# A change to a kernel

A Trainium2 kernel in raw Bass. Each change is traced through the code before it is run; then its result is given, and at the end why.

## The inputs

From the reference program:

~~~python
D_MODEL = 1024
BATCH = 1
SEQ = 512
DEPTH = 1
DEC_BATCH = 8
DEC_SEQ = 1
PAST_LEN = 1024
PAGE_SIZE = 128
ATTN_WIDTH = D_MODEL // 2
MLSTM_WIDTH = D_MODEL - ATTN_WIDTH
A_HEAD_DIM = 64
A_HEADS = ATTN_WIDTH // A_HEAD_DIM
M_HEADS = 4
M_HEAD_DIM = MLSTM_WIDTH // M_HEADS
MOBA_BLOCK = 256
MOBA_TOPK = 3
Q_CHUNK = 64
MLSTM_CHUNK = 64
D_FF = 4 * D_MODEL
RMS_EPS = 1e-6
NEG_INF = float('-inf')
OFF_QA = 0
OFF_KA = ATTN_WIDTH
OFF_VA = 2 * ATTN_WIDTH
OFF_QM = 3 * ATTN_WIDTH
OFF_KM = OFF_QM + MLSTM_WIDTH
OFF_VM = OFF_QM + 2 * MLSTM_WIDTH
OFF_OM = OFF_QM + 3 * MLSTM_WIDTH
OFF_G = OFF_QM + 4 * MLSTM_WIDTH
IN_WIDTH = OFF_G + 2 * M_HEADS
kernel_name = 'hymba_moba_mlstm_step'
_drawn_inputs = setup_inputs
def setup_inputs(seed: int = 0) -> dict:
    key = jax.random.key(seed)
    ks = jax.random.split(key, 20)
    f32 = jnp.float32
    n_pages = PAST_LEN // PAGE_SIZE
    n_phys = (DEC_BATCH * n_pages * 5) // 4
    nrm = jax.random.normal
    x_prompt = nrm(ks[0], (BATCH, SEQ, D_MODEL), f32)
    x_sample = nrm(ks[1], (DEC_BATCH, DEC_SEQ, D_MODEL), f32)
    cache_k = nrm(ks[2], (DEPTH, n_phys, PAGE_SIZE, A_HEADS, A_HEAD_DIM), f32)
    cache_v = nrm(ks[3], (DEPTH, n_phys, PAGE_SIZE, A_HEADS, A_HEAD_DIM), f32)
    page_table = jax.random.permutation(ks[4], n_phys)[:DEC_BATCH * n_pages].reshape(DEC_BATCH, n_pages).astype(jnp.int32)
    state_C = 2.0 * nrm(ks[5], (DEPTH, DEC_BATCH, M_HEADS, M_HEAD_DIM, M_HEAD_DIM), f32)
    state_n = 2.0 * nrm(ks[6], (DEPTH, DEC_BATCH, M_HEADS, M_HEAD_DIM), f32)
    state_m = nrm(ks[7], (DEPTH, DEC_BATCH, M_HEADS), f32)
    ln1_w = 1.0 + 0.05 * nrm(ks[8], (DEPTH, D_MODEL), f32)
    w_in = nrm(ks[9], (DEPTH, D_MODEL, IN_WIDTH), f32) * D_MODEL ** -0.5
    b_i = 0.1 * nrm(ks[10], (DEPTH, M_HEADS), f32)
    b_f = 3.0 + 0.5 * nrm(ks[11], (DEPTH, M_HEADS), f32)
    b_gates = jnp.concatenate([b_i, b_f], axis=-1)
    mlstm_norm_w = 1.0 + 0.05 * nrm(ks[12], (DEPTH, MLSTM_WIDTH), f32)
    w_out = nrm(ks[13], (DEPTH, ATTN_WIDTH + MLSTM_WIDTH, D_MODEL), f32) * D_MODEL ** -0.5
    ln2_w = 1.0 + 0.05 * nrm(ks[14], (DEPTH, D_MODEL), f32)
    w_up = nrm(ks[15], (DEPTH, D_MODEL, D_FF), f32) * D_MODEL ** -0.5
    w_down = nrm(ks[16], (DEPTH, D_FF, D_MODEL), f32) * D_FF ** -0.5
    lnf_w = 1.0 + 0.05 * nrm(ks[17], (D_MODEL,), f32)
    return {'x_prompt': x_prompt, 'x_sample': x_sample, 'cache_k': cache_k, 'cache_v': cache_v,
            'page_table': page_table, 'state_C': state_C, 'state_n': state_n, 'state_m': state_m,
            'ln1_w': ln1_w, 'w_in': w_in, 'b_gates': b_gates, 'mlstm_norm_w': mlstm_norm_w,
            'w_out': w_out, 'ln2_w': ln2_w, 'w_up': w_up, 'w_down': w_down, 'lnf_w': lnf_w}
def setup_inputs(seed=0):
    import zlib
    import numpy as np
    out = dict(_drawn_inputs(seed))
    spreads = {}
    factors = {'mlstm_norm_w': 2.926}
    for name, (base, spread) in spreads.items():
        noise = np.random.default_rng([zlib.crc32(name.encode()), seed]).standard_normal(out[name].shape)
        drawn = base * np.exp(spread * noise) if base else spread * noise
        out[name] = __import__('jax').numpy.asarray(drawn.astype(out[name].dtype))
    for name, factor in factors.items():
        out[name] = (out[name] * factor).astype(out[name].dtype)
    return out
~~~

## The kernel

This version passes the check below. Parts that the changes do not touch are left out, as marked.

~~~python
from contextlib import ExitStack
import concourse.bass as bass
from concourse import mybir
ALU = mybir.AluOpType
ACT = mybir.ActivationFunctionType
AX = mybir.AxisListType
F32 = mybir.dt.float32
F32R = mybir.dt.float32r
I32 = mybir.dt.int32
P = 128
D = 1024
KT = D // P
SEQ = 512
NT = SEQ // P
NS = 8
TOK = SEQ + NS
HALF = TOK // 2
AH, AD = 8, 64
MH, MD = 4, 128
PAGES, PAGE = 8, 128
AW = AH * AD
EPS = 1e-6
MASKED = -1e30
ASCALE = AD ** -0.5
MSCALE = MD ** -0.5
QA, KA, VA, QM, KM, VM, OM = (4 * i for i in range(7))
GATE_COL = 28 * P
IN_ORDER = [c + t for c in (QA, QM, KM, VM, KA, VA, OM) for t in range(4)]
N_IN, N_OUT = 28, 8
G_OUT = N_IN
G_MLP = N_IN + N_OUT
QUARTERS = 4
N_MAIN = G_MLP + 16 * QUARTERS
WSLOTS = 4
AHEAD = 3
DVE_LO = 28
MIX_ORDER = (4, 5, 6, 7, 0, 1, 2, 3)
LOW = 32
BASE = 16512
def z_ready(c):
    return 2 * (IN_ORDER.index(c) + 1)
def plan():
    tasks = [[] for _ in range(G_MLP)]
    def at(g, *names):
        tasks[g] += names
# ... lines 46 to 50 left out
    def scores(g, n=2):
        for _ in range(n):
            at(g, ("score", *divmod(chunks[0], 4)))
            chunks[0] += 1
    chunks = [0]
    for g in range(6, 17):
        if g in (8, 10, 12, 14, 16):
            at(g, ("qb", (g - 4) // 2))
        scores(g, 2 if g < 16 else 0)
    at(16, ("sm_prep",), ("vs_tok",), ("tok", VM, 0), ("tok", VM, 1), ("sm_c", 0), ("sm_c", 1))
    scores(16)
    at(17, ("sm_r", 0), ("sm_r", 1), ("sm_c", 2), ("tok", VM, 2), ("tok", VM, 3), ("sm_c", 3), ("sm_r", 2),
       ("tok", KM, 0), ("tok", KM, 1))
    scores(17)
    at(18, ("qb", 7), ("sm_r", 3), ("sm_c", 4), ("tok", KM, 2))
    scores(18, 1)
    at(18, ("ml_m", 0), ("tok", KM, 3), ("sm_c", 5), ("sm_r", 4), ("ml_k", 0))
    scores(18, 1)
    at(18, ("ml_m", 1))
# ... lines 70 to 75 left out
    scores(20, 1)
    at(20, ("ml_o", 1), ("ml_t", 0))
    scores(20, 1)
    at(20, ("ml_m", 3))
    at(21, ("ml_k", 3), ("ml_n", 1), ("tok", KA, 0))
    scores(21, 1)
    at(21, ("ml_o", 2), ("tok", KA, 1), ("ml_t", 1))
    scores(21, 1)
    at(21, ("sm_den",))
    at(22, ("ml_n", 2), ("ml_o", 3), ("tok", KA, 2), ("tok", KA, 3), ("ml_t", 2), ("ml_kw", 0))
    at(23, ("ml_mc", 0), ("ml_n", 3), ("gate",), ("ml_kw", 1), ("sm_out",))
    at(24, ("ml_mc", 1), ("ml_t", 3), ("ks_tok",), ("tok", VA, 0), ("tok", VA, 1), ("tok", VA, 2), ("mx_t",), ("ml_kw", 2),
       ("tok", VA, 3), ("own",), ("sm_end",), ("om", 0, 0))
    at(25, ("ml_mc", 2), ("mx_b",), ("att_s", 0), ("va_s",), ("ml_kw", 3))
    at(26, ("ml_mc", 3), ("p_sum",), ("att_s", 1), ("zsum",), ("att_d", 0), ("om", 0, 1))
    at(27, ("v_hi", 0, 0), ("v_hi", 0, 1))
    for h in range(AH):
        if h > 0:
            at(27, ("att_d", h))
            if h + 1 < AH:
                at(27, ("att_s", h + 1))
        at(27, ("v_lo", h), ("att_t", h))
        if h < 6:
            at(27, ("om", (h + 2) // 2, (h + 2) % 2))
        if h == AH - 1:
            at(27, ("mix", 0), ("mix", 1))
        at(27, ("pv", h))
        if h == 0:
            at(27, ("weights", N_IN - 1))
        if h + 1 < NS:
            at(27, ("v_hi", h + 1, 0))
        at(27, ("att_o", h))
        if h + 1 < NS:
            at(27, ("v_hi", h + 1, 1))
        at(27, ("pv_sum", h))
    at(27, ("pv_tok",), ("mix", 2), ("mix", 3), ("pv_end",))
    for n in range(4, KT):
        at(27, ("mix", n))
    for j in range(KT):
        at(G_OUT + j // 2, ("xt", j))
    at(G_OUT, ("xt_s",))
    for j in range(KT):
        at(min(G_OUT + j + 1, G_MLP - 1), ("x2", j))
    scratch = {
        "gates": 2, "gcols": 1, "qs_tok": 1, "qb": 1, "vs_tok": 1, "tok": 1, "sm_prep": 2, "sm_c": 1,
        "sm_r": 1, "ml_m": 1, "ml_k": 3,
        "ml_o": 2, "ml_t": 1, "ml_mc": 1, "sm_den": 1, "sm_out": 2, "ks_tok": 1, "gate": 1, "mx_t": 1,
        "own": 1, "va_s": 1, "mx_b": 1, "zsum": 1, "att_s": 3, "att_t": 3, "att_o": 1,
        "pv_end": 1, "xt": 1, "xt_s": 1,
    }
    jobs = {}
    def job(*key):
        jobs[key] = len(jobs)
# ... lines 129 to 146 left out
TASKS, JOBS = plan()
def build(nc, x_prompt, x_sample, cache_k, cache_v, page_table, state_C, state_n, state_m, ln1_w, w_in,
# ... lines 149 to 152 left out
    with ctx:
        ctx.enter_context(nc.allow_non_contiguous_dma(reason="a few hundred elements of gates and states"))
        end = [BASE]
        def place(name, shape, dt=F32, at=None):
            size = 4
            for n in shape[1:]:
                size *= n
            off = end[0] if at is None else at
            t = nc.alloc_sbuf_tensor_at(name, shape, dt, offset=off)
            if at is None:
                end[0] = off + (size + 31) // 32 * 32
            return t, off
        raw, _ = place("raw", [P, 2, KT, 2 * P])
        w_hi, _ = place("w_hi", [P, WSLOTS, KT, P], F32R)
        w_lo, _ = place("w_lo", [P, WSLOTS, KT, P], F32R)
        act_hi, act_hi_at = place("act_hi", [P, KT, TOK], F32R)
        act_lo, act_lo_at = place("act_lo", [P, KT, TOK], F32R)
        v_hi, _ = place("v_hi", [P, PAGES, TOK], F32R, at=act_hi_at)
        v_lo, _ = place("v_lo", [P, PAGES, TOK], F32R, at=act_lo_at)
        y_out, _ = place("y_out", [P, NT + 1, D], at=act_hi_at)
        y_junk, _ = place("y_junk", [P, 512], at=act_hi_at + 4 * (NT + 1) * D)
        zT, z_at = place("zT", [P, N_IN, TOK])
        h_hi, _ = place("h_hi", [P, KT, TOK], F32R, at=z_at)
        h_lo, _ = place("h_lo", [P, KT, TOK], F32R, at=z_at + 4 * KT * TOK)
        tail_at = z_at + 4 * 2 * KT * TOK
        relu, _ = place("relu", [P, 2, TOK], at=tail_at)
        relu2, _ = place("relu2", [P, 2, TOK], at=tail_at + 4 * 2 * TOK)
        rstd2, _ = place("rstd2", [P, TOK], at=tail_at + 4 * 4 * TOK)
        mix_hi, _ = place("mix_hi", [P, KT, TOK], F32R, at=z_at + 4 * KM * TOK)
        mix_lo_att, _ = place("mix_lo_att", [P, 4, TOK], F32R, at=z_at + 4 * OM * TOK)
        mix_lo_ml, _ = place("mix_lo_ml", [P, 4, TOK], F32R, at=z_at + 4 * KA * TOK)
        x_sq, _ = place("x_sq", [P, 2, TOK], at=z_at + 4 * VA * TOK)
        sq_sum, _ = place("sq_sum", [P, TOK], at=z_at + 4 * (VA + 2) * TOK)
        km_tok, _ = place("km_tok", [P, NT, AW], at=z_at + 4 * VM * TOK)
        om_at = z_at + 4 * OM * TOK
        qs_split, _ = place("qs_split", [LOW + NS, AW], F32R, at=om_at)
        vs_split, _ = place("vs_split", [LOW + NS, AW], F32R, at=om_at + 4 * AW)
        k_stage, _ = place("k_stage", [P, 2, AW], at=om_at + 8 * AW)
        xT, x_at = place("xT", [P, KT, TOK])
        rows, _ = place("rows", [4, 6, TOK], at=x_at)
        att = 1280
        mA, _ = place("mA", [P, 2, att], at=x_at)
        m_h0, _ = place("m_h0", [P, NT, MD], at=x_at + 8 * att)
        m_kw, _ = place("m_kw", [P, NT, MD], at=x_at + 8 * att + 2048)
        sm_at = x_at + 8 * att + 4096
        sm_b, _ = place("sm_b", [P, MH, 3, NS], at=sm_at)
        sm_kw, _ = place("sm_kw", [P, MH, NS], at=sm_at + 384)
        sm_n, _ = place("sm_n", [P, NS, MH], at=sm_at + 512)
        sm_q, _ = place("sm_q", [P, NS, MH], at=sm_at + 640)
        sm_h, _ = place("sm_h", [P, NS, MH], at=sm_at + 768)
        sm_t, _ = place("sm_t", [P, NS, MH], at=sm_at + 896)
        n_rows, _ = place("n_rows", [NS * MH, MD], at=sm_at + 1024)
        n_new_rows, _ = place("n_new_rows", [NS * MH, MD], at=sm_at + 1536)
        pr, _ = place("pr", [P, 2, att], at=x_at)
        pT, _ = place("pT", [P, att], at=x_at + 8 * att)
        kv, kv_at = place("kv", [P, PAGES, AW])
        x_tok, _ = place("x_tok", [P, NT, D], at=kv_at)
        x_tok2, _ = place("x_tok2", [P, NT, D], at=kv_at)
        prod, prod_at = place("prod", [P, 2, 2 * AW])
        x_s, _ = place("x_s", [NS, D], at=prod_at)
        x_s2, _ = place("x_s2", [NS, D], at=prod_at)
        C_stage, _ = place("C_stage", [P, MH, MD], at=prod_at + 2048)
        S_split, _ = place("S_split", [P, NS, PAGES, 2 * AH], F32R, at=prod_at)
        junk, _ = place("junk", [P, D], at=x_at)
        lnf_b, _ = place("lnf_b", [P, D], at=prod_at + 4096)
        t_at = prod_at + 4096
        gate, _ = place("gate", [P, NS, 4, AH], at=t_at)
        gate_min, _ = place("gate_min", [P, NS, AH], at=t_at + 1024)
        taken, _ = place("taken", [P, NS, AH], at=t_at + 1280)
        page_max, _ = place("page_max", [P, NS, AH], at=t_at + 1536)
        own, _ = place("own", [P, NS, AH], at=t_at + 1792)
        smax, _ = place("smax", [P, NS, AH], at=t_at + 2048)
        own_p, _ = place("own_p", [P, NS, AH], at=t_at + 2304)
        zrec, _ = place("zrec", [P, NS, AH], at=t_at + 2560)
        own_prod, _ = place("own_prod", [P, 4, NS], at=t_at + 3072)
        mx_col, _ = place("mx_col", [NS * AH, 1], at=t_at + 3200)
        v_tok, v_at = place("v_tok", [P, NT, AW])
        m_h1, _ = place("m_h1", [P, NT, MD], at=v_at)
        m_hs = m_h0, m_h1
        vm_tok, vm_at = place("vm_tok", [P, NT, MH, MD + 1])
        wg_hi, _ = place("wg_hi", [P, KT, P], F32R, at=vm_at)
        wg_lo, _ = place("wg_lo", [P, KT, P], F32R, at=vm_at + 4 * D)
        p_norm, _ = place("p_norm", [P, 2, NT, P], at=vm_at)
        pv_masked, _ = place("pv_masked", [2 * AH, 2, AW], at=vm_at + 8 * AW)
        cs_at = z_at + 4 * VA * TOK
        Cs, _ = place("Cs", [P, 4, MH, MD], at=cs_at)
        par_rows, _ = place("par_rows", [KT + MH, P], at=cs_at)
        ln1_rows, _ = place("ln1_rows", [KT, P], at=cs_at + 2048)
        wg_raw, _ = place("wg_raw", [P, KT, 8], at=cs_at + 512)
        xn_s, _ = place("xn_s", [P, KT, NS], at=cs_at + 768)
        S, _ = place("S", [P, NS, PAGES, AH])
        Qb, qb_at = place("Qb", [P, 2, AW])
        pv_tok, _ = place("pv_tok", [NS, AW], at=qb_at)
        pick, _ = place("pick", [2 * AH, 2 * NS - 1])
        own_head, _ = place("own_head", [2 * AH, AH])
        M_split, _ = place("M_split", [LOW + MH, SEQ], F32R)
        both, _ = place("both", [LOW + NS, NS], F32R)
        ident, _ = place("ident", [P, P])
        causal, _ = place("causal", [P, P])
        ones, _ = place("ones", [P, 1])
        even, _ = place("even", [P, 2])
        par, _ = place("par", [P, 20])
        ss, _ = place("ss", [P, 8])
        rs, _ = place("rs", [P, 8])
        power, _ = place("power", [P, 1])
        rstd1, _ = place("rstd1", [P, TOK])
        g_col, _ = place("g_col", [P, 2, NT, MH])
        MS, _ = place("MS", [P, MH])
        w_end, _ = place("w_end", [P, MH, NT])
        m_den, _ = place("m_den", [P, NT])
        m_ss, _ = place("m_ss", [P, NT])
        m_rs, _ = place("m_rs", [P, NT])
        m_s, _ = place("m_s", [4, NS])
        y_ss, _ = place("y_ss", [P, NT + 1, 2])
        y_ms, _ = place("y_ms", [P, NT + 1])
        nc_col, _ = place("nc_col", [P, MH])
        rmax, _ = place("rmax", [P, 2, NT])
        nmax, _ = place("nmax", [P, 2, NT])
        rsum, _ = place("rsum", [P, 2, NT])
        rrec, _ = place("rrec", [P, 2, NT])
        bias_i, _ = place("bias_i", [4, 1])
        bias_f, _ = place("bias_f", [4, 1])
        m0_row, _ = place("m0_row", [4, NS])
        s_rows, _ = place("s_rows", [4, 3, NS])
        pt, _ = place("pt", [1, NS * PAGES], I32)
        assert end[0] <= nc.sbuf_usable_end, (end[0], nc.sbuf_usable_end)
        acc = ctx.enter_context(nc.psum_tensor("acc", [P, 4, 512], F32))
        scr = ctx.enter_context(nc.psum_tensor("scr", [P, 4, 512], F32))
        def sem(name):
            return ctx.enter_context(nc.semaphore(name))
# ... lines 283 to 309 left out
        s_ident_ok = sem("ident_ok")
        s_causal_ok = sem("causal_ok")
        s_wg_zero = sem("wg_zero")
# ... lines 313 to 345 left out
        s_sm_pow = sem("sm_pow")
        s_sm_end = sem("sm_end")
        s_ml_tri = sem("ml_tri")
        s_ml_ms = sem("ml_ms")
        s_ml_pow = sem("ml_pow")
        s_ml_hr = sem("ml_hr")
        s_ml_wend = sem("ml_wend")
        s_ml_kw = sem("ml_kw")
        s_att_nmax = sem("att_nmax")
        s_norm_ok = sem("norm_ok")
        s_own_head = sem("own_head")
        s_qs_hi = sem("qs_hi")
        s_vs_hi = sem("vs_hi")
        s_pv_used = sem("pv_used")
        s_pv_masked = sem("pv_masked")
        s_v_hi = sem("v_hi")
        s_v_lo_a = sem("v_lo_a")
        s_v_lo_b = sem("v_lo_b")
        s_p_hi = sem("p_hi")
        s_p_lo = sem("p_lo")
        s_pv_sum = sem("pv_sum")
        s_pv_tok = sem("pv_tok")
        s_om_exp = sem("om_exp")
        s_gated = sem("gated")
        s_mix_hi = sem("mix_hi")
# ... lines 371 to 388 left out
        s_act_chain = sem("act_chain")
        s_pool_chain = sem("pool_chain")
        scr_free = [sem(f"scr_free{i}") for i in range(4)]
        kv_in = [sem(f"kv_in{i}") for i in range(PAGES)]
# ... lines 393 to 397 left out
        def bank(*key):
            return scr[:, JOBS[key] % 4, :]
        def open_job(pe, *key):
            n = JOBS[key]
            if n >= 4:
                pe.wait_ge(scr_free[n % 4], n // 4)
            return scr[:, n % 4, :]
        def full(eng, *key):
            eng.wait_ge(s_scr_full, JOBS[key] + 1)
            return bank(*key)
        def free(ins, *key):
            ins.then_inc(scr_free[JOBS[key] % 4], 1)
        def evacuated(eng, *key):
            n = JOBS[key]
            eng.wait_ge(scr_free[n % 4], n // 4 + 1)
        def value_split(eng, b, j):
            n = j // 2
            if n < 2:
                eng.wait_ge(s_v_lo_a, 2 * b + n + 1)
            else:
                eng.wait_ge(s_v_lo_b, 2 * b + n - 1)
        block = ctx.enter_context(nc.Block())
        A_COL = [0, 512, 896, 1152]
        P_COL = [0, 128, 384, 768]
        def tiles(t):
            return [t[:, k, :] for k in range(t.shape[1])]
        Y_FIRST = {12: (0, 1), 13: (2, 3), 14: (NT,)}
# ... lines 425 to 431 left out
            def unit(r, src, first=True):
                if r >= 2:
                    sp.wait_ge(s_w_lo_ok, 2 * (r - 1))
                sp.dma_start(raw[:, r % 2, :, :], src.rearrange("(k p) n -> p k n", p=P))\
                  .then_inc(raw_in[r % 2], 16)
            def in_unit(r):
                c = IN_ORDER[2 * r] * P
                unit(r, w_in[0, :, c:c + 2 * P])
            def pages(cache, b, step):
                for j in range(PAGES):
                    page = sp.value_load(pt[0:1, b * PAGES + j:b * PAGES + j + 1], min_val=0, max_val=n_phys - 1)
                    if 1 <= step <= NS:
                        sp.wait_ge(s_kmul_ok, 4 * (step - 1) + j // 2 + 1)
                    elif step > NS:
                        value_split(sp, b - 1, j)
                    src = cache[0, bass.ds(page, 1), :, :, :].rearrange("o p h d -> p (o h d)")
                    sp.dma_start(kv[:, j, :], src).then_inc(kv_in[j], 16)
# ... lines 449 to 480 left out
            def mlp(i):
                for u in range(8):
                    r = 18 + 8 * i + u
                    sp.wait_ge(s_w_lo_ok, 2 * (r - 1))
                    if u < 4:
                        src = w_up[0, :, bass.ds(i * D + u * 2 * P, 2 * P)]
                    else:
                        src = w_down[0, bass.ds(i * D, D), (u - 4) * 2 * P:(u - 3) * 2 * P]
                    sp.dma_start(raw[:, u % 2, :, :], src.rearrange("(k p) n -> p k n", p=P))\
                      .then_inc(raw_in[u % 2], 16)
# ... lines 491 to 501 left out
        def _(pe):
            def main(g, slot, side, parts, k_ready=None, order=range(KT), between=None, first_half=None):
                hi, lo = parts
                pe.wait_ge(s_w_lo_ok, g + 1)
                def three(half, n, k):
                    cols = slice(half * HALF, (half + 1) * HALF)
                    out = acc[:, 2 * side + half, 0:HALF]
                    pe.matmul(out, w_hi[:, slot, k, :], hi[k][:, cols], start=(n == 0), stop=False)
                    pe.matmul(out, w_hi[:, slot, k, :], lo[k][:, cols], start=False, stop=False)
                    mm = pe.matmul(out, w_lo[:, slot, k, :], hi[k][:, cols], start=False, stop=(n == KT - 1))
                    if n == KT - 1:
                        mm.then_inc(s_half_done, 1)
                def bank_free(half):
                    if not isinstance(g, int) or g >= 2:
                        pe.wait_ge(s_acc_evac, 2 * (g - 2) + half + 1)
# ... lines 517 to 531 left out
            def done(mm):
                mm.then_inc(s_scr_full, 1)
            def to_tok(key, tiles, cols, n):
                out = open_job(pe, *key)
                for t in range(4):
                    mm = pe.transpose(out[0:n, t * P:(t + 1) * P], zT[:, tiles + t, cols], ident[:, :])
                done(mm)
            def every(col, n=P):
                return col.to_broadcast([n, P])
            pe.wait_ge(s_ident_ok, 4)
            for i in range(NT):
                pe.wait_ge(x_in[i], 16)
                if i == 2:
                    out = open_job(pe, "param", 0)
                    pe.wait_ge(s_ln1_in, 16)
                    pe.transpose(out[:, 0:KT], ln1_rows[:, :], ident[0:KT, 0:KT])
                    pe.wait_ge(x_in[NT], 16)
                    for j in range(KT):
                        mm = pe.transpose(out[:, 32 + j * NS:32 + (j + 1) * NS], x_s[:, j * P:(j + 1) * P],
                                          ident[0:NS, 0:NS])
                    done(mm)
                for j in range(KT):
                    if j == 7 and i < 2:
                        continue
                    out = acc[:, j, :] if j < 4 else bank("xn", j)
                    if j == 7 and i == 2:
                        open_job(pe, "xn", j)
# ... lines 559 to 564 left out
            def task(name, *a):
                if name == "gates":
                    pe.wait_ge(s_wg_lo_ok, 2)
                    for half in range(2):
                        cols = slice(half * HALF, (half + 1) * HALF)
                        out = open_job(pe, "gates", half)[:, 0:HALF]
                        for k in range(KT):
# ... lines 572 to 583 left out
                elif name == "qs_tok":
                    pe.wait_ge(s_acc_evac, z_ready(QA + 3))
                    to_tok(("qs_tok", 0), QA, slice(SEQ, TOK), NS)
                elif name == "vs_tok":
                    pe.wait_ge(s_acc_evac, z_ready(VM + 3))
                    to_tok(("vs_tok", 0), VM, slice(SEQ, TOK), NS)
                elif name == "ks_tok":
                    to_tok(("ks_tok", 0), KA, slice(SEQ, TOK), NS)
                elif name == "va_s":
                    to_tok(("va_s", 0), VA, slice(SEQ, TOK), NS)
# ... lines 594 to 669 left out
                elif name == "ml_t":
# ... lines 671 to 675 left out
                    done(mm)
                elif name == "ml_mc":
                    h, = a
                    pe.wait_ge(s_ml_kw, h + 1)
                    out = open_job(pe, "ml_mc", h, 0)
                    for j in range(NT):
                        mm = pe.matmul(out[:, 0:MD + 1], m_kw[:, j, :], vm_tok[:, j, h, :],
                                       start=(j == 0), stop=(j == NT - 1))
                    done(mm)
                elif name == "gate":
                    pe.wait_ge(s_kred_ok, 4 * NS)
                    out = open_job(pe, "gate", 0)
                    done(pe.matmul(out, every(ones[:, :]), S[:, :, :, :].rearrange("p b g h -> p (b g h)"),
                                   start=True, stop=True))
                elif name == "mx_t":
                    pe.wait_ge(s_samp_dve, 1)
                    out = open_job(pe, "mx_t", 0)
                    done(pe.transpose(out[0:NS * AH, 0:P], page_max[:, :, :].rearrange("p b h -> p (b h)"),
                                      ident[:, :]))
                elif name == "own":
                    pe.wait_ge(s_samp_dve, 2)
                    out = open_job(pe, "own", 0)
                    for odd in range(2):
                        mm = pe.matmul(out[:, odd * 32:(odd + 1) * 32], every(even[:, odd:odd + 1]),
                                       own_prod[:, :, :].rearrange("p t b -> p (t b)"), start=True, stop=True)
                    done(mm)
                elif name == "mx_b":
                    evacuated(pe, "mx_t", 0)
                    out = open_job(pe, "mx_b", 0)
                    done(pe.matmul(out[:, 0:NS * AH], every(mx_col[:, :], NS * AH), ident[0:NS * AH, 0:NS * AH],
# ... lines 706 to 711 left out
                elif name == "pv":
# ... lines 713 to 715 left out
                    if b >= 2:
                        pe.wait_ge(s_pv_masked, b - 1)
                    out = acc[:, 1 + b % 2, :]
                    for j in range(PAGES):
                        value_split(pe, b, j)
                        pe.matmul(out[0:2 * AH, :], S_split[:, b, j, :], v_hi[:, j, 0:AW], start=(j == 0), stop=False)
                        mm = pe.matmul(out[0:2 * AH, :], S_split[:, b, j, :], v_lo[:, j, 0:AW], start=False,
                                       stop=(j == PAGES - 1))
                        if j % 2 == 1:
                            mm.then_inc(s_pv_used, 1)
                elif name == "pv_sum":
                    b, = a
                    pe.wait_ge(s_pv_masked, b + 1)
                    if b == 0:
                        pe.wait_ge(s_acc_evac, 2 * (N_IN - 1))
                    pe.matmul(acc[0:NS, 0, :], pick[:, NS - 1 - b:2 * NS - 1 - b], pv_masked[:, b % 2, :],
                              start=(b == 0), stop=(b == NS - 1)).then_inc(s_pv_sum, 1)
                elif name == "pv_end":
                    pe.wait_ge(s_pv_tok, 1)
                    out = open_job(pe, "pv_end", 0)
                    for t in range(4):
                        mm = pe.transpose(out[:, t * NS:(t + 1) * NS], pv_tok[:, t * P:(t + 1) * P],
                                          ident[0:NS, 0:NS])
                    done(mm)
                elif name == "att_s":
                    h, = a
# ... lines 742 to 765 left out
                elif name == "att_o":
                    h, = a
                    if h == 0:
                        for i in range(NT):
                            evacuated(pe, "tok", VA, i, 0)
                    pair = slice(h // 2 * P, (h // 2 + 1) * P)
                    out = open_job(pe, "att_o", h, 0)
                    for j in range(NT):
# ... lines 774 to 792 left out
            def sums_of_squares():
                pe.wait_ge(s_sq_added, KT - 1)
                out = open_job(pe, "sumsq", 0)
                for i in range(NT + 1):
                    n = P if i < NT else NS
                    mm = pe.matmul(out[0:n, i:i + 1], sq_sum[:, i * P:i * P + n], ones[:, :],
                                   start=True, stop=True)
                done(mm)
            def norm_to_rows(name="rstd2", made=s_rs2_pow):
                pe.wait_ge(made, 2)
                for half, parts in enumerate((range(NT), (NT,))):
                    out = open_job(pe, name, half)
                    for n, c in enumerate(parts):
                        m = P if c < NT else NS
                        mm = pe.matmul(out[:, n * P:n * P + m], every(rs[0:m, c:c + 1], m),
                                       ident[0:m, 0:m], start=True, stop=True)
                    done(mm)
            def x_split(k):
                if k < 4:
                    pe.wait_ge(s_x_lo, k + 1)
                else:
                    evacuated(pe, "xn", k)
# ... lines 815 to 827 left out
                def mixed(k):
                    pe.wait_ge(s_mix_lo, k + 1)
# ... lines 830 to 832 left out
            def y_to_tok(i, part):
                n = P if i < NT else NS
                out = open_job(pe, "yt", i, part)
                for j in range(4):
                    mm = pe.transpose(out[0:n, j * P:(j + 1) * P], xT[:, 4 * part + j, i * P:i * P + n], ident[:, :])
                done(mm)
# ... lines 839 to 842 left out
                        def normed(k):
                            pe.wait_ge(s_x2_lo, k + 1)
# ... lines 845 to 849 left out
                        def hidden(k):
                            pe.wait_ge(s_hs_lo, 8 * i + k + 1)
# ... lines 852 to 863 left out
        def weight_hi(act, g, slot, r_slot, r_round):
            act.wait_ge(raw_in[r_slot], 16 * (r_round + 1))
            if not isinstance(g, int) or g >= WSLOTS:
                act.wait_ge(s_half_done, 2 * (g - WSLOTS + 1))
            side = slot % 2
            act.activation(w_hi[:, slot, :, :], raw[:, r_slot, :, side * P:(side + 1) * P], ACT.Copy)\
               .then_inc(s_w_hi_ok, 1)
        def weight_lo(eng, g, slot, r_slot):
            eng.wait_ge(s_w_hi_ok, g + 1)
            side = slot % 2
            eng.tensor_tensor(w_lo[:, slot, :, :], raw[:, r_slot, :, side * P:(side + 1) * P],
                               w_hi[:, slot, :, :].bitcast(F32), ALU.subtract).then_inc(s_w_lo_ok, 1)
        def value_lo(eng, b, n, made):
            eng.wait_ge(s_v_hi, 4 * b + n + 1)
            pair = slice(2 * n, 2 * n + 2)
            eng.tensor_tensor(v_lo[:, pair, 0:AW], kv[:, pair, :], v_hi[:, pair, 0:AW].bitcast(F32),
                              ALU.subtract).then_inc(made, 1)
        @block.scalar
        def _(act):
            chain = [0]
            def link(ins):
                chain[0] += 1
                ins.then_inc(s_act_chain, 1)
                act.wait_ge(s_act_chain, chain[0])
            def split(g):
                weight_hi(act, g, g % WSLOTS, g // 2 % 2, g // 4)
# ... lines 890 to 894 left out
            def square_sum(i):
                act.wait_ge(x_in[i], 16)
                n = P if i < NT else NS
                x = x_tok[:, i, :] if i < NT else x_s[:, :]
                done = (0, NT, 1, 2, NT - 1).index(i)
                if done >= 1:
                    act.wait_ge(s_x_sq_ok, done)
                act.activation(junk[0:n, :], x, ACT.Square, accum_out=ss[0:n, i:i + 1]).then_inc(s_x_sq_ok, 1)
# ... lines 903 to 929 left out
            def copy_out(dst, src, *key):
                free(act.activation(dst, src, ACT.Copy), *key)
            def task(name, *a):
# ... lines 933 to 1060 left out
                elif name == "v_hi":
# ... lines 1062 to 1064 left out
                    for n in (2 * part, 2 * part + 1):
# ... lines 1066 to 1069 left out
                        pair = slice(2 * n, 2 * n + 2)
                        act.activation(v_hi[:, pair, 0:AW], kv[:, pair, :], ACT.Copy).then_inc(s_v_hi, 1)
                elif name == "att_t":
                    h, = a
# ... lines 1074 to 1115 left out
            def load_state(b):
                act.dma_start(Cs[:, b % 4, :, :], state_C[0, b].rearrange("h d e -> d h e")).then_inc(C_in[b % 4], 16)
            squares = [0]
            def y_square(i, part):
                n = P if i < NT else NS
                out = full(act, "yt", i, part)
                if squares[0] >= 1:
                    act.wait_ge(s_y_sq, squares[0])
                act.activation(y_junk[0:n, :], out[0:n, :], ACT.Square, accum_out=y_ss[0:n, i, part:part + 1])\
                   .then_inc(s_y_sq, 1)
                squares[0] += 1
            def y_scale(i):
                n = P if i < NT else NS
                evacuated(act, "yt", i, 0)
                act.wait_ge(s_y_pow, i + 1)
                act.activation(y_out[0:n, i, 0:512], y_out[0:n, i, 0:512], ACT.Copy, scale=y_ms[0:n, i:i + 1])\
                   .then_inc(s_y_half, 1)
# ... lines 1133 to 1166 left out
        @block.gpsimd
        def _(pool):
            def rsqrt(x, n, free_size):
                return pool.tensor_tensor(x, x, power[0:n, :].to_broadcast([n, free_size]), ALU.pow)
            pool.memset(ident[:, :], 0.0).then_inc(s_pool_chain, 1)
            pool.memset(causal[:, :], 0.0).then_inc(s_pool_chain, 1)
            pool.memset(ones[:, :], 1.0).then_inc(s_pool_chain, 1)
            pool.memset(power[:, :], -0.5).then_inc(s_pool_chain, 1)
            pool.memset(even[:, :], 0.0).then_inc(s_pool_chain, 1)
            pool.memset(pick[:, :], 0.0).then_inc(s_pool_chain, 1)
            pool.memset(wg_hi[:, :, :].bitcast(F32), 0.0).then_inc(s_wg_zero, 1)
            pool.memset(wg_lo[:, :, :].bitcast(F32), 0.0).then_inc(s_wg_zero, 1)
            pool.wait_ge(s_pool_chain, 6)
            pool.memset(pick[:, NS - 1:NS], 1.0).then_inc(s_ident_ok, 1)
            pool.affine_select(out=ident[:, :], in_=ident[:, :], compare_op=ALU.not_equal, fill=1.0, base=0,
                               pattern=[[-1, P]], channel_multiplier=1).then_inc(s_ident_ok, 1)
            pool.affine_select(out=causal[:, :], in_=causal[:, :], compare_op=ALU.is_ge, fill=MASKED, base=0,
                               pattern=[[-1, P]], channel_multiplier=1).then_inc(s_causal_ok, 1)
            pool.affine_select(out=even[:, 0:1], in_=even[:, 0:1], compare_op=ALU.is_ge, fill=1.0, base=-64,
                               pattern=[[1, 1]], channel_multiplier=1).then_inc(s_ident_ok, 1)
            pool.affine_select(out=even[:, 1:2], in_=even[:, 1:2], compare_op=ALU.is_ge, fill=1.0, base=63,
                               pattern=[[1, 1]], channel_multiplier=-1).then_inc(s_ident_ok, 1)
            for rows_split in (qs_split, vs_split, M_split):
                pool.memset(rows_split[:, :].bitcast(F32), 0.0).then_inc(s_sel_ok, 1)
# ... lines 1191 to 1201 left out
            def task(name, *a):
# ... lines 1203 to 1208 left out
                elif name == "score":
# ... lines 1210 to 1217 left out
                    pool.tensor_tensor(prod[:, n % 2, :].rearrange("p (j n) -> p j n", j=2),
                                       kv[:, 2 * c:2 * c + 2, :],
                                       Qb[:, b % 2:b % 2 + 1, :].to_broadcast([P, 2, AW]), ALU.mult)\
                        .then_inc(s_kmul_ok, 1)
                elif name == "sm_c":
# ... lines 1223 to 1233 left out
                    evacuated(pool, "ml_m", h, 0)
                    for j in range(NT):
                        blk = mA[:, h % 2, A_COL[j]:A_COL[j] + P]
                        pool.affine_select(out=blk, in_=blk, compare_op=ALU.is_ge, fill=0.0, base=0,
                                           pattern=[[1, P]], channel_multiplier=-1).then_inc(s_ml_tri, 1)
                elif name == "ml_n":
                    h, = a
                    pool.wait_ge(s_ml_ms, h + 1)
                    rsqrt(m_rs[:, :], P, NT).then_inc(s_ml_pow, 1)
                elif name == "v_lo":
                    b, = a
                    value_lo(pool, b, 0, s_v_lo_a)
                    value_lo(pool, b, 1, s_v_lo_a)
            for g in range(G_MLP):
                n = g + AHEAD
                if n >= DVE_LO and g != N_IN - 1:
                    if n == DVE_LO:
                        pool.wait_ge(s_w_lo_ok, DVE_LO)
                    weight_lo(pool, n, n % WSLOTS, n // 2 % 2)
# ... lines 1253 to 1265 left out
                pool.wait_ge(s_y_ms_ok, i + 1)
                rsqrt(y_ms[0:n, i:i + 1], n, 1).then_inc(s_y_pow, 1)
        @block.vector
        def _(dve):
            chain = [0]
            def link(ins):
                chain[0] += 1
                ins.then_inc(s_dve_chain, 1)
                dve.wait_ge(s_dve_chain, chain[0])
            dve.wait_ge(s_ident_ok, 4)
            dve.tensor_tensor(own_head[:, :], ident[0:2 * AH, 0:AH], ident[0:2 * AH, AH:2 * AH], ALU.add)\
               .then_inc(s_own_head, 1)
            dve.tensor_tensor(both[:, :], ident[0:LOW + NS, 0:NS], ident[0:LOW + NS, LOW:LOW + NS], ALU.add)\
               .then_inc(s_sel_ok, 1)
            dve.wait_ge(s_par_ok, 1)
            for j in range(KT):
                dve.wait_ge(s_xhi_ok, j + 1)
                out = acc[:, j, :] if j < 4 else full(dve, "xn", j)
                ins = dve.scalar_tensor_tensor(out=act_lo[:, j, 0:SEQ], in0=out, scalar=par[:, j:j + 1],
                                               in1=act_hi[:, j, 0:SEQ].bitcast(F32), op0=ALU.mult, op1=ALU.subtract)
# ... lines 1286 to 1303 left out
            def sample_bh(c):
                return zT[:, c:c + MH, SEQ:TOK].rearrange("p h b -> p b h")
            def heads(r):
                return sm_b[:, :, r, :].rearrange("p h b -> p b h")
            def per_page(x):
                return x[:, :, :].unsqueeze(2).to_broadcast([P, NS, PAGES, AH])
            def task(name, *a):
                if name == "rows":
                    dve.wait_ge(s_small_in, 48)
                    for half in range(2):
                        cols = slice(half * HALF, (half + 1) * HALF)
                        out = full(dve, "gates", half)
                        dve.tensor_tensor(rows[:, 0, cols], out[0:4, 0:HALF], rstd1[0:4, cols], ALU.mult)
# ... lines 1317 to 1325 left out
                elif name == "rows_m":
# ... lines 1327 to 1333 left out
                    M = rows[:, 0, 0:SEQ]
# ... lines 1335 to 1474 left out
                    free(dve.tensor_copy(C_stage[:, h, :], out[:, 0:MD]), "ml_mc", h, 0)
                elif name == "gate":
# ... lines 1477 to 1498 left out
                    dve.tensor_reduce(page_max[:, :, :], S[:, :, :, :].rearrange("p b g h -> p b h g"), AX.X,
                                      ALU.max).then_inc(s_samp_dve, 1)
                elif name == "mx_t":
                    out = full(dve, "mx_t", 0)
                    free(dve.reduce_max(mx_col[:, :], out[0:NS * AH, 0:P], AX.X), "mx_t", 0)
                    dve.tensor_tensor(own_prod[:, :, :], zT[:, QA:QA + 4, SEQ:TOK], zT[:, KA:KA + 4, SEQ:TOK],
                                      ALU.mult).then_inc(s_samp_dve, 1)
                elif name == "own":
                    out = full(dve, "own", 0)
                    for odd in range(2):
                        ins = dve.tensor_copy(own[:, :, :].rearrange("p b (t o) -> p t b o", o=2)[:, :, :, odd],
                                              out[:, odd * 32:(odd + 1) * 32].rearrange("p (t b) -> p t b", t=4))
                    free(ins, "own", 0)
                elif name == "mx_b":
                    evacuated(dve, "own", 0)
                    out = full(dve, "mx_b", 0)[:, 0:NS * AH].rearrange("p (b h) -> p b h", b=NS)
                    free(dve.tensor_tensor(smax[:, :, :], out, own[:, :, :], ALU.max), "mx_b", 0)
                    evacuated(dve, "mx_b", 0)
                    dve.tensor_tensor(own_p[:, :, :], own[:, :, :], smax[:, :, :], ALU.subtract)
                    dve.tensor_tensor(S[:, :, :, :], S[:, :, :, :], per_page(smax), ALU.subtract)\
                       .then_inc(s_samp_sub, 1)
# ... lines 1520 to 1528 left out
                    link(dve.reciprocal(zrec[:, :, :], zrec[:, :, :]))
                    dve.wait_ge(s_p_hi, 1)
                    dve.tensor_tensor(S_split[:, :, :, AH:2 * AH], S[:, :, :, :],
                                      S_split[:, :, :, 0:AH].bitcast(F32), ALU.subtract).then_inc(s_p_lo, 1)
                elif name == "pv":
                    b, = a
                    dve.wait_ge(s_pv_used, 4 * (b + 1))
                    out = acc[:, 1 + b % 2, :]
                    dve.wait_ge(s_own_head, 1)
                    if b >= 2:
                        dve.wait_ge(s_pv_sum, b - 1)
                    dve.tensor_tensor(pv_masked[:, b % 2, :].rearrange("p (h d) -> p h d", h=AH),
                                      out[0:2 * AH, :].rearrange("p (h d) -> p h d", h=AH),
                                      own_head[:, :].unsqueeze(2).to_broadcast([2 * AH, AH, AD]), ALU.mult)\
                       .then_inc(s_pv_masked, 1)
                elif name == "pv_tok":
                    dve.wait_ge(s_pv_sum, NS)
                    dve.wait_ge(s_out_small, 16 * 5)
                    dve.tensor_copy(pv_tok[:, :], acc[0:NS, 0, :]).then_inc(s_pv_tok, 1)
                elif name == "pv_end":
                    out = full(dve, "pv_end", 0)
                    for odd in range(2):
                        rows64 = slice(64 * odd, 64 * odd + 64)
                        def by_tile(x):
                            return x[rows64, :, :].rearrange("p b (t o) -> p t b o", o=2)[:, :, :, odd]
                        tmp = own_prod[rows64, :, :]
                        link(dve.tensor_tensor(tmp, zT[rows64, VA:VA + 4, SEQ:TOK], by_tile(own_p), ALU.mult))
                        cache_part = out[rows64, 0:4 * NS].rearrange("p (t b) -> p t b", t=4)
                        ins = dve.tensor_tensor(tmp, tmp, cache_part, ALU.add)
# ... lines 1558 to 1632 left out
            def evac_copy(g):
                for half in range(2):
                    dve.wait_ge(s_half_done, 2 * g + half + 1)
                    cols = slice(half * HALF, (half + 1) * HALF)
                    dve.tensor_tensor(zT[:, IN_ORDER[g], cols], acc[:, 2 * (g % 2) + half, 0:HALF],
                                      rstd1[:, cols], ALU.mult).then_inc(s_acc_evac, 1)
            def evac_add(g, side, j, half):
                dve.wait_ge(s_half_done, 2 * g + half + 1)
                x = xT[:, j, half * HALF:(half + 1) * HALF]
                dve.tensor_tensor(x, acc[:, 2 * side + half, 0:HALF], x, ALU.add).then_inc(s_acc_evac, 1)
            for g in range(N_IN):
                if IN_ORDER[g] == VA:
# ... lines 1645 to 1693 left out
            def y_first(i):
                n = P if i < NT else NS
                out = full(dve, "yt", i, 0)
                dve.wait_ge(s_y_sq, y_order.index((i, 0)) + 1)
                dve.tensor_scalar(y_ms[0:n, i:i + 1], y_ss[0:n, i, 0:1], 1.0 / D, EPS, ALU.mult, ALU.add)
                free(dve.tensor_tensor(y_out[0:n, i, 0:512], out[0:n, :], lnf_b[0:n, 0:512], ALU.mult), "yt", i, 0)
# ... lines 1700 to 1714 left out
_INS = ["x_prompt", "x_sample", "cache_k", "cache_v", "page_table", "state_C", "state_n", "state_m", "ln1_w",
        "w_in", "b_gates", "mlstm_norm_w", "w_out", "ln2_w", "w_up", "w_down", "lnf_w"]
_OUTS = [(1, SEQ, D), (NS, 1, D), (1, 1, SEQ, AH, AD), (1, 1, SEQ, AH, AD), (1, 1, MH, MD, MD), (1, 1, MH, MD),
         (1, 1, MH), (1, NS, 1, AH, AD), (1, NS, 1, AH, AD), (1, NS, MH, MD, MD), (1, NS, MH, MD), (1, NS, MH)]
def kernel(**inputs):
# ... lines 1720 to 1725 left out
    for name in _INS:
        a = _np.ascontiguousarray(inputs[name])
        arrays[f"in_{name}_dram"] = a
        args.append(nc.dram_tensor(f"in_{name}_dram", a.shape, _mybir.dt.from_np(a.dtype), kind="ExternalInput").ap())
    for i, shape in enumerate(_OUTS):
        args.append(nc.dram_tensor(f"out_{i}_dram", shape, _mybir.dt.float32, kind="ExternalOutput").ap())
# ... lines 1732 to 1735 left out
~~~

## The check

Each version is built for the chip and then run in the instruction-level simulator with its race detector on. The run must end, and the outputs must be finite and agree with the reference within bounds. A version can fail by a data race, a semaphore race, a deadlock, NaN or inf, wrong values, a read of memory that it has not written, or a refusal by the build. The simulator fills memory that was never written with NaN and refuses most reads of bytes that still belong to an earlier tile.

## Change 1, to the kernel above

~~~diff
--- before.py
+++ after.py
@@ -84,11 +84,11 @@
     at(21, ("sm_den",))
     at(22, ("ml_n", 2), ("ml_o", 3), ("tok", KA, 2), ("tok", KA, 3), ("ml_t", 2), ("ml_kw", 0))
     at(23, ("ml_mc", 0), ("ml_n", 3), ("gate",), ("ml_kw", 1), ("sm_out",))
-    at(24, ("ml_mc", 1), ("ml_t", 3), ("ks_tok",), ("tok", VA, 0), ("tok", VA, 1), ("tok", VA, 2), ("mx_t",), ("ml_kw", 2),
-       ("tok", VA, 3), ("own",), ("sm_end",), ("om", 0, 0))
+    at(24, ("ml_mc", 1), ("ml_t", 3), ("ks_tok",), ("tok", VA, 0), ("tok", VA, 1), ("tok", VA, 2), ("mx_t",),
+       ("ml_kw", 2), ("tok", VA, 3), ("own",), ("sm_end",), ("om", 0, 0))
     at(25, ("ml_mc", 2), ("mx_b",), ("att_s", 0), ("va_s",), ("ml_kw", 3))
     at(26, ("ml_mc", 3), ("p_sum",), ("att_s", 1), ("zsum",), ("att_d", 0), ("om", 0, 1))
-    at(27, ("v_hi", 0, 0), ("v_hi", 0, 1))
+    at(27, ("v_hi", 0, 0), ("v_hi", 0, 1), ("pv_zero",))
     for h in range(AH):
         if h > 0:
             at(27, ("att_d", h))
@@ -107,7 +107,8 @@
         at(27, ("att_o", h))
         if h + 1 < NS:
             at(27, ("v_hi", h + 1, 1))
-        at(27, ("pv_sum", h))
+        if h % 4 == 3:
+            at(27, ("pv_sum", h // 4))
     at(27, ("pv_tok",), ("mix", 2), ("mix", 3), ("pv_end",))
     for n in range(4, KT):
         at(27, ("mix", n))
@@ -233,7 +234,7 @@
         wg_hi, _ = place("wg_hi", [P, KT, P], F32R, at=vm_at)
         wg_lo, _ = place("wg_lo", [P, KT, P], F32R, at=vm_at + 4 * D)
         p_norm, _ = place("p_norm", [P, 2, NT, P], at=vm_at)
-        pv_masked, _ = place("pv_masked", [2 * AH, 2, AW], at=vm_at + 8 * AW)
+        pv_masked, _ = place("pv_masked", [P, 2, AW], at=vm_at + 8 * AW)
         cs_at = z_at + 4 * VA * TOK
         Cs, _ = place("Cs", [P, 4, MH, MD], at=cs_at)
         par_rows, _ = place("par_rows", [KT + MH, P], at=cs_at)
@@ -243,7 +244,7 @@
         S, _ = place("S", [P, NS, PAGES, AH])
         Qb, qb_at = place("Qb", [P, 2, AW])
         pv_tok, _ = place("pv_tok", [NS, AW], at=qb_at)
-        pick, _ = place("pick", [2 * AH, 2 * NS - 1])
+        pick, _ = place("pick", [P, 12])
         own_head, _ = place("own_head", [2 * AH, AH])
         M_split, _ = place("M_split", [LOW + MH, SEQ], F32R)
         both, _ = place("both", [LOW + NS, NS], F32R)
@@ -358,6 +359,8 @@
         s_vs_hi = sem("vs_hi")
         s_pv_used = sem("pv_used")
         s_pv_masked = sem("pv_masked")
+        s_pv_zero = sem("pv_zero")
+        s_pick_ok = sem("pick_ok")
         s_v_hi = sem("v_hi")
         s_v_lo_a = sem("v_lo_a")
         s_v_lo_b = sem("v_lo_b")
@@ -538,7 +541,7 @@
                 done(mm)
             def every(col, n=P):
                 return col.to_broadcast([n, P])
-            pe.wait_ge(s_ident_ok, 4)
+            pe.wait_ge(s_ident_ok, 3)
             for i in range(NT):
                 pe.wait_ge(x_in[i], 16)
                 if i == 2:
@@ -724,12 +727,13 @@
                         if j % 2 == 1:
                             mm.then_inc(s_pv_used, 1)
                 elif name == "pv_sum":
-                    b, = a
-                    pe.wait_ge(s_pv_masked, b + 1)
-                    if b == 0:
+                    four, = a
+                    pe.wait_ge(s_pv_masked, 4 * four + 4)
+                    pe.wait_ge(s_pick_ok, 4)
+                    if four == 0:
                         pe.wait_ge(s_acc_evac, 2 * (N_IN - 1))
-                    pe.matmul(acc[0:NS, 0, :], pick[:, NS - 1 - b:2 * NS - 1 - b], pv_masked[:, b % 2, :],
-                              start=(b == 0), stop=(b == NS - 1)).then_inc(s_pv_sum, 1)
+                    pe.matmul(acc[0:NS, 0, :], pick[:, 4 - 4 * four:12 - 4 * four], pv_masked[:, four, :],
+                              start=(four == 0), stop=(four == 1)).then_inc(s_pv_sum, 1)
                 elif name == "pv_end":
                     pe.wait_ge(s_pv_tok, 1)
                     out = open_job(pe, "pv_end", 0)
@@ -1173,11 +1177,9 @@
             pool.memset(ones[:, :], 1.0).then_inc(s_pool_chain, 1)
             pool.memset(power[:, :], -0.5).then_inc(s_pool_chain, 1)
             pool.memset(even[:, :], 0.0).then_inc(s_pool_chain, 1)
-            pool.memset(pick[:, :], 0.0).then_inc(s_pool_chain, 1)
             pool.memset(wg_hi[:, :, :].bitcast(F32), 0.0).then_inc(s_wg_zero, 1)
             pool.memset(wg_lo[:, :, :].bitcast(F32), 0.0).then_inc(s_wg_zero, 1)
-            pool.wait_ge(s_pool_chain, 6)
-            pool.memset(pick[:, NS - 1:NS], 1.0).then_inc(s_ident_ok, 1)
+            pool.wait_ge(s_pool_chain, 5)
             pool.affine_select(out=ident[:, :], in_=ident[:, :], compare_op=ALU.not_equal, fill=1.0, base=0,
                                pattern=[[-1, P]], channel_multiplier=1).then_inc(s_ident_ok, 1)
             pool.affine_select(out=causal[:, :], in_=causal[:, :], compare_op=ALU.is_ge, fill=MASKED, base=0,
@@ -1240,6 +1242,9 @@
                     h, = a
                     pool.wait_ge(s_ml_ms, h + 1)
                     rsqrt(m_rs[:, :], P, NT).then_inc(s_ml_pow, 1)
+                elif name == "pv_zero":
+                    evacuated(pool, "ml_mc", MH - 1, 0)
+                    pool.memset(pv_masked[:, :, :], 0.0).then_inc(s_pv_zero, 1)
                 elif name == "v_lo":
                     b, = a
                     value_lo(pool, b, 0, s_v_lo_a)
@@ -1272,7 +1277,10 @@
                 chain[0] += 1
                 ins.then_inc(s_dve_chain, 1)
                 dve.wait_ge(s_dve_chain, chain[0])
-            dve.wait_ge(s_ident_ok, 4)
+            link(dve.memset(pick[:, :], 0.0))
+            for q in range(4):
+                dve.memset(pick[32 * q:32 * q + 2 * AH, 4 + q:5 + q], 1.0).then_inc(s_pick_ok, 1)
+            dve.wait_ge(s_ident_ok, 3)
             dve.tensor_tensor(own_head[:, :], ident[0:2 * AH, 0:AH], ident[0:2 * AH, AH:2 * AH], ALU.add)\
                .then_inc(s_own_head, 1)
             dve.tensor_tensor(both[:, :], ident[0:LOW + NS, 0:NS], ident[0:LOW + NS, LOW:LOW + NS], ALU.add)\
@@ -1535,14 +1543,14 @@
                     dve.wait_ge(s_pv_used, 4 * (b + 1))
                     out = acc[:, 1 + b % 2, :]
                     dve.wait_ge(s_own_head, 1)
-                    if b >= 2:
-                        dve.wait_ge(s_pv_sum, b - 1)
-                    dve.tensor_tensor(pv_masked[:, b % 2, :].rearrange("p (h d) -> p h d", h=AH),
+                    dve.wait_ge(s_pv_zero, 1)
+                    own_rows = slice(32 * (b % 4), 32 * (b % 4) + 2 * AH)
+                    dve.tensor_tensor(pv_masked[own_rows, b // 4, :].rearrange("p (h d) -> p h d", h=AH),
                                       out[0:2 * AH, :].rearrange("p (h d) -> p h d", h=AH),
                                       own_head[:, :].unsqueeze(2).to_broadcast([2 * AH, AH, AD]), ALU.mult)\
                        .then_inc(s_pv_masked, 1)
                 elif name == "pv_tok":
-                    dve.wait_ge(s_pv_sum, NS)
+                    dve.wait_ge(s_pv_sum, 2)
                     dve.wait_ge(s_out_small, 16 * 5)
                     dve.tensor_copy(pv_tok[:, :], acc[0:NS, 0, :]).then_inc(s_pv_tok, 1)
                 elif name == "pv_end":
~~~

### Trace

1. The hunks, in order.
 - Task list: the `at(24, ...)` lines are only rewrapped. `("pv_zero",)` joins slot 27 after the first two `v_hi`. `pv_sum` now comes only at h = 3 and h = 7, with arguments 0 and 1.
 - `pv_masked` grows from 16 to 128 partitions, at the same offset. `pick` goes from `[16, 15]` to `[P, 12]`.
 - Two new semaphores: `s_pv_zero` and `s_pick_ok`.
 - PE: the wait on `s_ident_ok` drops from 4 to 3. `pv_sum` becomes a K = 128 matmul into `acc[0:NS, 0, :]`.
 - GpSimd: both `pick` memsets go, the chain wait is 5, and a `pv_zero` task is added.
 - DVE: `pick` is built there, the ident wait is 3, `pv` writes to a shifted row group without the `s_pv_sum` wait, and `pv_tok` waits for 2.

2. Space. `pick` was 15 × 4 = 60 bytes, rounded to 64; it is now 48, rounded to 64. `pv_masked` is placed with `at=`, so `end[0]` does not move. There is no growth.

3. The start-up counts. `s_pool_chain` now gets ident, causal, ones, power and even: 5 increments, and the wait is 5. `s_ident_ok` gets ident, `even[:, 0:1]` and `even[:, 1:2]`: 3, matching `pe.wait_ge(s_ident_ok, 3)` and the DVE's wait. The removed fourth increment was the `pick` memset itself. `ones` and `power` are still complete before any ident increment, since the chain wait stands ahead of the selects. Whether an unprinted line waits on `s_ident_ok` at 4 or on a later chain value cannot be seen.

4. Construction of `pick`. `link(dve.memset(pick[:, :], 0.0))` raises `s_dve_chain` and waits for it, so the ones memsets cannot overtake the zero. `chain` is a counter, so later `link` calls shift by one consistently. The four memsets write rows 0–15 column 4, rows 32–47 column 5, rows 64–79 column 6 and rows 96–111 column 7: disjoint, start partitions 0/32/64/96. Each raises `s_pick_ok`, total 4, and PE waits for 4, the full count.

5. Does the matmul choose the right rows? For four = 0 the stationary is `pick[:, 4:12]`: column 4 + q becomes output row q, so rows 0–3 get samples 0–3 and rows 4–7 get zero columns 8–11. For four = 1 it is `pick[:, 0:8]`: columns 0–3 are zero, and column 4 + q becomes output row 4 + q. Sample b = 5 was written to `slice(32, 48)` of half 1, so q = 1 and row 5. Sample 7: rows 96–111, row 7. Operands are `[128, 8]` and `[128, 512]`, output `[8, 512]`: one bank, M = 8, all F32. The indices agree.

6. Are all 128 rows of `pv_masked` written before PE reads them? DVE writes only 16 of each 32, so rows 16–31, 48–63 and so on depend on the zeroing. Stale finite data would be multiplied by zero in `pick`, but stale NaN would not vanish. `pool.memset(pv_masked[:, :, :], 0.0)` covers both halves, DVE waits `s_pv_zero` ≥ 1 before its first write, and PE waits `s_pv_masked` ≥ 4. The path is pool, DVE, PE, and all rows hold defined data.

7. Does the memset destroy live bytes? It covers vm_at + 4096 to vm_at + 8192 on all partitions, where formerly 16 were used. Sharers by placement:
 - `wg_lo`, vm_at + 4096 to + 8192, read by the early gates matmuls.
 - `vm_tok`, 4·4·129·4 = 8256 bytes from vm_at, so overlapping.
 - `p_norm`, 2·4·128·4 = 4096 bytes, ending exactly where `pv_masked` starts.
 The last printed reader of `vm_tok` is `ml_mc` with h = 3. `evacuated(pool, "ml_mc", MH - 1, 0)` uses key ("ml_mc", 3, 0), the same key as `open_job(pe, "ml_mc", h, 0)`. The DVE copy that frees it has first waited through `full`, which follows the last of those matmuls. Earlier `vm_tok` matmuls are older on PE, and the Trainium skill's TensorE page states that matmuls start and complete in program order. So the clear is ordered after them.

8. Could the pool wait deadlock? `ml_mc` 3 is in slot 26, and its evacuation on DVE needs nothing from the pool's slot-27 tasks in the printed lines. After `pv_zero`, pool goes on to `v_lo` 0, which PE `pv` 0 needs; DVE `pv` 0 needs both. PE and DVE reach slot 26 first, so no cycle forms. Unhandled names fall through on engines whose printed chain has no such branch; the dispatch ends are partly left out.

9. The removed `s_pv_sum` wait on DVE guarded reuse of two halves by eight samples. Now b = 0..3 use half 0 at four row groups, b = 4..7 half 1: eight distinct places, no reuse. `pv_sum` 0 reads half 0 while DVE may already write b = 4 into half 1, whose byte ranges differ. PSUM reuse is guarded on PE by `pe.wait_ge(s_pv_masked, b - 1)`: b = 2 waits for 1, which frees bank 1; b = 7 waits for 6, sample 5's read of bank 2. That line is untouched.

10. Moved PE wait: `pe.wait_ge(s_acc_evac, 2 * (N_IN - 1))`, 54, moves from h = 0 to h = 3. Does anything between lean on it? `pv` 0 precedes the old wait and itself writes bank 1, which needs g = 26's second half, count 54. `pv` 1 writes bank 2, which needs 55, so the old wait never sufficed. Their guard lies in the unprinted lines of `pv` (713–715). Bank 0's own guard still precedes its first matmul.

11. Counts around the end. `pv_sum` posts 1 at h = 3 and 2 at h = 7; `pv_tok` waits for 2, in slot order after both. PE at four = 1 waits `s_pv_masked` ≥ 8, reached once DVE finishes `pv` 7, which needs `s_pv_used` 32, from `pv` 7's four marked matmuls, older on PE. Accumulation: start at four = 0, stop at four = 1, and `pv` uses other banks, so the bits of bank 0 stay. No printed line elsewhere waits on `s_pv_sum`.

12. The shifted DVE write: inputs are PSUM partitions 0–15 and `own_head` partitions 0–15, output starts at 0, 32, 64 or 96. The hang described on the Trainium skill's VectorE page needs two SBUF tensor inputs in different quadrants; here one input is in PSUM and both start in quadrant 0. That page's model treats input and output start quadrants as separate state; no rule there demands that they match. The output is 4-byte SBUF data, and the three shapes are `[16, 8, 64]`.

13. Weighing. Every suspicion closed on printed code; the leftovers are unprinted waits on `s_ident_ok`, `s_pool_chain` or `s_pv_sum`, where a stale count would hang. The riskiest new access is the 128-partition memset over `vm_tok`, closed by `evacuated(pool, "ml_mc", MH - 1, 0)`. The forecast is that the version should run to the end with the same sums.

Verdict before the run: it passes the check (chance of passing: 88 in 100).

### Result

The version passed the check.

## Why change 1 passed

A near version failed with a data race:

~~~text
RaceCondition: Serialization hazard (Pool instruction with Q7 core 2 writing SBUF partitions 32-47 then Pool instruction with Q7 core 0 writing SBUF partitions 32-47): the earlier instruction is Pool instruction #12 and engine Pool is only synchronized with Pool instructions through #10 when the current instruction issues; two Q7 cores both reading, or both writing, the same 16 SBUF partitions at the same time can corrupt data and hang the Pool engine (seen on trn2 hardware). Make the Pool engine wait for the earlier instruction's completion before it issues the current one.
Earlier instruction:
[cut]
~~~

From that version to this one:

~~~diff
--- before.py
+++ after.py
@@ -361,4 +361,5 @@
         s_pv_masked = sem("pv_masked")
         s_pv_zero = sem("pv_zero")
+        s_pick_ok = sem("pick_ok")
         s_v_hi = sem("v_hi")
         s_v_lo_a = sem("v_lo_a")
@@ -541,5 +542,5 @@
             def every(col, n=P):
                 return col.to_broadcast([n, P])
-            pe.wait_ge(s_ident_ok, 7)
+            pe.wait_ge(s_ident_ok, 3)
             for i in range(NT):
                 pe.wait_ge(x_in[i], 16)
@@ -729,4 +730,5 @@
                     four, = a
                     pe.wait_ge(s_pv_masked, 4 * four + 4)
+                    pe.wait_ge(s_pick_ok, 4)
                     if four == 0:
                         pe.wait_ge(s_acc_evac, 2 * (N_IN - 1))
@@ -1176,10 +1178,7 @@
             pool.memset(power[:, :], -0.5).then_inc(s_pool_chain, 1)
             pool.memset(even[:, :], 0.0).then_inc(s_pool_chain, 1)
-            pool.memset(pick[:, :], 0.0).then_inc(s_pool_chain, 1)
             pool.memset(wg_hi[:, :, :].bitcast(F32), 0.0).then_inc(s_wg_zero, 1)
             pool.memset(wg_lo[:, :, :].bitcast(F32), 0.0).then_inc(s_wg_zero, 1)
-            pool.wait_ge(s_pool_chain, 6)
-            for q in range(4):
-                pool.memset(pick[32 * q:32 * q + 2 * AH, 4 + q:5 + q], 1.0).then_inc(s_ident_ok, 1)
+            pool.wait_ge(s_pool_chain, 5)
             pool.affine_select(out=ident[:, :], in_=ident[:, :], compare_op=ALU.not_equal, fill=1.0, base=0,
                                pattern=[[-1, P]], channel_multiplier=1).then_inc(s_ident_ok, 1)
@@ -1279,5 +1278,8 @@
                 ins.then_inc(s_dve_chain, 1)
                 dve.wait_ge(s_dve_chain, chain[0])
-            dve.wait_ge(s_ident_ok, 7)
+            link(dve.memset(pick[:, :], 0.0))
+            for q in range(4):
+                dve.memset(pick[32 * q:32 * q + 2 * AH, 4 + q:5 + q], 1.0).then_inc(s_pick_ok, 1)
+            dve.wait_ge(s_ident_ok, 3)
             dve.tensor_tensor(own_head[:, :], ident[0:2 * AH, 0:AH], ident[0:2 * AH, AH:2 * AH], ALU.add)\
                .then_inc(s_own_head, 1)
~~~

The likeliest place to break was which engine writes ones at partitions 32, 64 and 96. This version uses `dve.memset(pick[32 * q:32 * q + 2 * AH, 4 + q:5 + q], 1.0)`, behind `link(dve.memset(pick[:, :], 0.0))`; every printed Pool operand starts at partition 0, so each Q7 core keeps its own 16 partitions.

The near version put those four memsets on `pool`. The message gives the deciding rule: two Q7 cores writing the same 16 partitions need the earlier instruction complete, whatever bytes they touch. Cores count from the operand's start partition, so in `pick[32:48]` core 0 writes partitions 32-47, while in a 128-partition operand core 2 does. The GPSIMD skill page agrees that consecutive Pool instructions are no barrier between cores.

The pair is not named by its lines. `pool.wait_ge(s_pool_chain, 6)` covers the six chained memsets, the last being `pick`, which fits "through #10". The `wg_hi` and `wg_lo` memsets follow without chain increments, so #12 is likely `wg_lo` and the later instruction likely q = 1. Different buffers did not help.

The new `pool.memset(pv_masked[:, :, :], 0.0)` starts at partition 0. In the original kernel the ones memset was `pick[:, NS - 1:NS]` on 16 partitions from 0: core 0 again.

The trace in hindsight. The forecast was right. Step 4 came nearest: it listed the four start partitions and the DVE order, but never asked why the writes left Pool, and step 7 did not set the Pool memset beside its neighbours by core.

Step 13 is false in "Every suspicion closed on printed code": step 10 left `pv`'s bank guard to lines 713–715, and step 7's DVE wait "through `full`" stands in left-out lines. Step 8 also rested on partly left-out dispatch. Step 12 closed on the absence of a rule. Step 9 is false in saying that DVE may write b = 4 while `pv_sum` 0 reads: `dve.wait_ge(s_pv_used, 4 * (b + 1))` waits for the matmuls of `pv` 4, which stand after `pv_sum` 0 in PE order. Its conclusion holds all the same.

The pass settles, for the simulator, the stale-count doubt on `s_ident_ok`, `s_pool_chain` and `s_pv_sum`, the PSUM guard and the pool wait. The shifted DVE write was not run on a chip.

To carry over, when a Pool compute write starts at a partition other than 0, count its Q7 cores from that start and check for a completion wait or an explicit drain that covers every earlier Pool instruction in which another core wrote the same 16 partitions, even in another buffer.
